# A change to a kernel

A Trainium2 kernel in raw Bass. Each change is traced through the code before it is run; then its result is given, and at the end why.

## The inputs

From the reference program:

~~~python
D_MODEL = 1024
BATCH = 1
SEQ = 256
DEPTH = 2
CHUNK = 64
HEAD_DIM = 64
ATTN_WIDTH = D_MODEL // 2
RWKV_WIDTH = D_MODEL - ATTN_WIDTH
N_Q_HEADS = ATTN_WIDTH // HEAD_DIM
N_KV_HEADS = 2
GQA_GROUP = N_Q_HEADS // N_KV_HEADS
KV_WIDTH = N_KV_HEADS * HEAD_DIM
WINDOW = 128
WINDOW_CHUNKS = WINDOW // CHUNK
N_RWKV_HEADS = RWKV_WIDTH // HEAD_DIM
DECAY_LORA = max(32, int(round(1.8 * D_MODEL ** 0.5 / 32)) * 32)
AAA_LORA = max(32, int(round(1.8 * D_MODEL ** 0.5 / 32)) * 32)
GATE_LORA = max(32, int(round(0.6 * D_MODEL ** 0.8 / 32)) * 32)
RWKV_LNX_EPS = 64e-5
PEER_HEADS = 8
PEER_TOPK = 16
N_SUBKEYS = 128
N_EXPERTS = N_SUBKEYS * N_SUBKEYS
PEER_HALF = 128
PEER_TOKEN_BLOCK = 128
PLE_DIM = 256
NORM_EPS = 1e-6
NEG_INF = -1e30
OFF_Q = 0
OFF_K = OFF_Q + ATTN_WIDTH
OFF_V = OFF_K + KV_WIDTH
OFF_RWKV = OFF_V + KV_WIDTH
RWKV_IN = 3 * RWKV_WIDTH + DECAY_LORA + AAA_LORA + GATE_LORA
IN_WIDTH = OFF_RWKV + RWKV_IN
kernel_name = "hybrid_swa_rwkv7_peer_block"
~~~

The reference program's inputs, by name, type and shape:

~~~text
x: float32 [1, 256, 1024]
p: float32 [2, 1, 256, 256]
norm_mix: float32 [2, 1024]
w_in: float32 [2, 1024, 2592]
b_in: float32 [2, 2592]
attn_sinks: float32 [2, 8]
attn_out_norm: float32 [2, 512]
rwkv_mu: float32 [2, 1824]
rwkv_w0: float32 [2, 512]
rwkv_w_up: float32 [2, 64, 512]
rwkv_a0: float32 [2, 512]
rwkv_a_up: float32 [2, 64, 512]
rwkv_g_up: float32 [2, 160, 512]
rwkv_k_k: float32 [2, 512]
rwkv_k_a: float32 [2, 512]
rwkv_r_k: float32 [2, 8, 64]
rwkv_lnx_w: float32 [2, 512]
rwkv_lnx_b: float32 [2, 512]
w_out: float32 [2, 1024, 1024]
norm_ffn: float32 [2, 1024]
peer_wq: float32 [2, 1024, 2048]
peer_keys: float32 [2, 2, 128, 128]
peer_u: float32 [2, 16384, 1024]
peer_v: float32 [2, 16384, 1024]
norm_ple: float32 [2, 1024]
ple_proj: float32 [2, 256, 1024]
ple_gate: float32 [2, 1024, 1024]
norm_final: float32 [1024]
~~~

## The kernel

This version passes the check below. Parts that the changes do not touch are left out, as marked.

~~~python
from contextlib import ExitStack
import numpy as np
import concourse.bass as bass
from concourse import mybir
F32 = mybir.dt.float32
F32R = mybir.dt.float32r
BF16 = mybir.dt.bfloat16
U32 = mybir.dt.uint32
ALU = mybir.AluOpType
ACT = mybir.ActivationFunctionType
AX = mybir.AxisListType
P = 128
DEPTH, SEQ, D = 2, 256, 1024
TB = SEQ // P
KT = D // P
CHUNK, HD, NH, NKV = 64, 64, 8, 2
NCHUNK = SEQ // CHUNK
# ... lines 18 to 21 left out
QKV_TILES, T_K, T_V = 6, 4, 5
# ... lines 23 to 33 left out
RING, SLABW = 4, 2048
# ... lines 35 to 50 left out
LEVELS = 6
PT_BANKS, AOT_BANKS = (3, 0, 1, 2, 3, 0), (3, 0)
def fills(layer, n):
    per_layer = S_ALL // RING - (1 if n % RING else 0)
    return layer * per_layer + n // RING + 1
def spreads_after(e):
    if e < A_LOOP + 4:
        return [e // 2 - A_LOOP // 2] if e in (A_LOOP, A_LOOP + 2) else []
# ... lines 59 to 66 stand in the diff
        order += [(4 * g + i, 0), (4 * g + 4 + i, 1)]
    for i in range(4):
        order += [(4 * g + i, 1), (4 * g + 4 + i, 0)]
    return order
class Tile:
    def __init__(self, layer, slab, half, count, low, by_pool):
        self.layer, self.slab, self.half, self.count, self.low, self.by_pool = layer, slab, half, count, low, by_pool
def projection_tile(layer, stage, k):
    slab, first = {"in": (S_IN, 0), "out": (S_OUT, IN_TILES), "wq": (S_WQ, IN_TILES + KT), "ple": (S_PLE, N_PRE)}[stage]
    peer = stage == "ple"
    by_pool = stage == "wq" and k >= WQ_DVE
    low = layer * POOL_ALL + k - WQ_DVE if by_pool else layer * DVE_ALL + first + k + (DVE_U + DVE_V - POOL_WQ) * peer
    return Tile(layer, slab + k // 2, k % 2, layer * N_ALL + first + k + 2 * NSUB * peer, low, by_pool)
def hybrid_encoder(nc, x, w_slabs, peer_slabs, vecs, consts, p_t, g_final, out):
    with ExitStack() as ctx:
        def sem(name):
            return ctx.enter_context(nc.semaphore(name))
        first = (nc.sbuf_base + 31) // 32 * 8
        def place(name, at, shape, dt=F32):
            return nc.alloc_sbuf_tensor_at(name, [P] + shape, dt, offset=4 * (first + at))
# ... lines 87 to 94 left out
        stat = place("stat", 19168, [256])
# ... lines 96 to 98 left out
        R = M + 8192
# ... lines 100 to 107 left out
        prods = place("prods", R + 2048, [TB * NH, 4, CHUNK])
# ... lines 109 to 115 left out
        kmod = place("kmod", M + 6144, [4, SEQ])
        rnorm = place("rnorm", M + 7168, [4, SEQ])
        bvec = place("bvec", M + 8192, [4, SEQ])
        rkprod = place("rkprod", M + 9216, [4, SEQ])
        Mt = place("Mt", R + 6144, [2, TB * NH, CHUNK])
        X = place("X", R + 8192, [TB * NH, CHUNK])
# ... lines 122 to 129 stand in the diff
        lg0 = place("lg0", R + 10240, [NH, P])
        lg1 = place("lg1", R + 11264, [NH, 2 * P])
        PT0 = place("PT0", R + 13312, [NH, P])
        PT1 = place("PT1", R + 14336, [NH, 2, P])
        wcum = place("wcum", R + 10240, [4, SEQ])
        ar = place("ar", R + 11264, [4, TB, 2, P])
        bt = place("bt", R + 13312, [4, SEQ])
        kt = place("kt", R + 14336, [4, SEQ])
        vtok = place("vtok", R + 15360, [TB, 512])
        btok = place("btok", R + 16384, [TB, 512])
        ktok = place("ktok", R + 17408, [TB, 512])
        avec = place("avec", R + 17408, [4, SEQ])
# ... lines 142 to 148 stand in the diff
        xg_s = place("xg_s", R + 23552, [2, SEQ])
        GA = place("GA", R, [HELD, SEQ])
        WH = place("WH", R + 16384, [2, SEQ], F32R)
        WL = place("WL", R + 16896, [2, SEQ], F32R)
        hot1 = place("hot1", R + 17408, [2, GROUP, NSUB], BF16)
        hot2 = place("hot2", R + 18432, [2, 3, GROUP, QT], BF16)
# ... lines 155 to 174 left out
        PS = ctx.enter_context(nc.psum_tensor("PS", [P, 8, 512], F32))
        ident = cst[:, K_ID:K_ID + P]
        ones2 = cst[:, K_ONES:K_ONES + P]
        iota = cst[:, K_IOTA:K_IOTA + NSUB]
        iota16 = cst[:, K_IOTA16:K_IOTA16 + TOPK]
        ssq, rstd = stat[:, 0:2], stat[:, 2:4]
        amax, anm, arow, asink, aden = (stat[:, 8 + 16 * i:24 + 16 * i] for i in range(5))
        gmean, gvar = stat[:, 96:112], stat[:, 112:128]
# ... lines 183 to 188 stand in the diff
        filled = [sem(f"filled{i}") for i in range(RING)]
        part_hi, low_dve, low_pool, part_used = (sem(n) for n in ("part_hi", "low_dve", "low_pool", "part_used"))
        zeros_made = sem("zeros_made")
        sumsq, rms, xn_ready, xT_ps, hT_hi, hT_lo = (sem(n) for n in ("sumsq", "rms", "xn_ready", "xT_ps", "hT_hi", "hT_lo"))
        x_ready = sem("x_ready")
        bq_ready, in_evac, mixed = (sem(n) for n in ("bq_ready", "in_evac", "mixed"))
        vtA_ps, vtA_ready, sc_ps, lg_made, nm_ready, p_ready = (sem(n) for n in ("vtA_ps", "vtA_ready", "sc_ps", "lg_made", "nm_ready", "p_ready"))
        pT_ps, pT_ready, pv_ps, ao_ready, ao_ssq, ao_ms, ao_rms, ao_normed, aoT_ps, yTa_hi, yTa_ready = (
            sem(n) for n in ("pT_ps", "pT_ready", "pv_ps", "ao_ready", "ao_ssq", "ao_ms", "ao_rms", "ao_normed", "aoT_ps", "yTa_hi", "yTa_ready"))
        lora_in, lora_ps, gates_ready, g_ready = (sem(n) for n in ("lora_in", "lora_ps", "gates_ready", "g_ready"))
        kk_ready = sem("kk_ready")
        sqk_ready, kss_ps, kss_max, knorm, csum_ready, decay_ready = (
            sem(n) for n in ("sqk_ready", "kss_ps", "kss_max", "knorm", "csum_ready", "decay_ready"))
        rk_ready, bonus_ps, bonus_ready, bkt_ready, tok_ps, tok_ready = (
# ... lines 203 to 210 stand in the diff
        bd_ready, bexp_ready, slot_ready, slot_ps, slot_T = (sem(n) for n in ("bd_ready", "bexp_ready", "slot_ready", "slot_ps", "slot_T"))
        parts_made, repeated = sem("parts_made"), sem("repeated")
        is_i2_made, hots_made, spread_ps, gated = (sem(n) for n in ("is_i2_made", "hots_made", "spread_ps", "gated"))
        ga_ready, w_hi, w_lo, peer_ps = (sem(n) for n in ("ga_ready", "w_hi", "w_lo", "peer_ps"))
        sgm_ready, ple_sum = (sem(n) for n in ("sgm_ready", "ple_sum"))
        out_ready, out_done = sem("out_ready"), sem("out_done")
        dve_step, act_step, pool_step = sem("dve_step"), sem("act_step"), sem("pool_step")
        block = ctx.enter_context(nc.Block())
        def raw(slab, part):
            return ring[:, slab % RING, part * D:(part + 1) * D]
# ... lines 221 to 225 left out
        def _(sp):
# ... lines 227 to 229 left out
            def load(layer, n, src):
                sp.dma_start(ring[:, n % RING, :], src).then_inc(filled[n % RING], 16)
# ... lines 232 to 284 left out
        def _(pool):
# ... lines 286 to 289 left out
            def link(ins):
                steps[0] += 1
                ins.then_inc(pool_step, 1)
                pool.wait_ge(pool_step, steps[0])
            def norm(r):
                for tb in range(TB):
                    pool.wait_ge(sumsq, TB * r + tb + 1)
                    link(pool.tensor_scalar(rstd[:, tb:tb + 1], ssq[:, tb:tb + 1], EPS, None, ALU.add))
                    pool.tensor_tensor(rstd[:, tb:tb + 1], rstd[:, tb:tb + 1], minus_half, ALU.pow).then_inc(rms, 1)
            for L in range(DEPTH):
# ... lines 300 to 305 stand in the diff
                    pool.wait_ge(prod_ready, 8 * L + 2 * g + 2)
                    for lv in range(2):
                        pool.tensor_tensor(Mt[:, lv, 4 * g:4 * g + 4], prods[:, 4 * g:4 * g + 4, 0], level(lv, 4), ALU.mult).then_inc(mt_ready, 1)
                for lv in range(2, LEVELS):
                    if lv == 2:
                        pool.wait_ge(xm_ready, 4 * LEVELS * L + 4)
                    else:
                        pool.wait_ge(m_ps, 4 * (LEVELS - 1) * L + 4 * (lv - 2))
                    pool.tensor_tensor(Mt[:, lv % 2], prods[:, :, 0], level(lv, 16), ALU.mult).then_inc(mt_ready, 1)
                norm(3 * L + 1)
                for k in range(WQ_DVE, HC):
# ... lines 317 to 319 left out
                    pool.tensor_tensor(low[:, b], raw(tile.slab, tile.half), high[:, b].bitcast(F32), ALU.subtract).then_inc(low_pool, 1)
                def split_tile(half, place, count, j):
                    pool.wait_ge(part_hi, count + 1)
                    b = (c0[L] + j) % DEEP
                    pool.tensor_tensor(low[:, b], ring[:, place, half * D:(half + 1) * D], high[:, b].bitcast(F32), ALU.subtract).then_inc(low_pool, 1)
# ... lines 325 to 330 left out
        def _(act):
            steps = [0]
            def link(ins):
                steps[0] += 1
                ins.then_inc(act_step, 1)
                act.wait_ge(act_step, steps[0])
            def split(tile):
                if tile.count >= DEEP:
                    act.wait_ge(part_used, tile.count - DEEP + 1)
                act.wait_ge(filled[tile.slab % RING], 16 * fills(tile.layer, tile.slab))
                act.copy(high[:, tile.count % DEEP], raw(tile.slab, tile.half)).then_inc(part_hi, 1)
            def norm(r, gain, meanwhile=None):
                for tb in range(TB):
# ... lines 344 to 347 left out
                    act.activation(xn[:, tb], xres[:, tb], ACT.Square, scale=D ** -0.5, accum_out=ssq[:, tb:tb + 1]).then_inc(sumsq, 1)
# ... lines 349 to 352 left out
                for k in range(KT):
                    act.wait_ge(xT_ps, 4 * r + k // 2 + 1)
                    act.activation(hTh[:, k], PS[:, k // 2, (k % 2) * SEQ:(k % 2 + 1) * SEQ], ACT.Identity, scale=gain[:, k:k + 1]).then_inc(hT_hi, 1)
            for L in range(DEPTH):
# ... lines 357 to 368 left out
                if L == 0:
                    act.wait_ge(in_p, 16)
                    act.copy(pTh[:], praw[:]).then_inc(p_hi, 1)
                def exps(tb):
# ... lines 373 to 377 left out
                    act.activation(asink[:, tb * NH:(tb + 1) * NH], asink[:, tb * NH:(tb + 1) * NH], ACT.Exp).then_inc(p_ready, 1)
                def evacuate_pT(n):
                    act.wait_ge(pT_ps, 6 * L + n + 1)
                    src = PS[:, PT_BANKS[n]]
                    if n < 2:
                        act.copy(PT0[:, 4 * n:4 * n + 4], src.rearrange("p (a b) -> p a b", a=4)).then_inc(pT_ready, 1)
                    else:
                        act.copy(PT1[:, 2 * (n - 2):2 * (n - 1)], src.rearrange("p (a c b) -> p a c b", a=2, c=2)).then_inc(pT_ready, 1)
                for m in range(IN_TILES):
                    tile = projection_tile(L, "in", m)
                    act.wait_ge(part_used, tile.count + 1)
                    src = PS[:, 4 + m % 4, 0:SEQ]
                    if m == 0:
                        act.wait_ge(bq_ready, L + 1)
                    if m < T_K:
                        act.activation(aT[:, m], src, ACT.Identity, bias=bq8[:, m:m + 1], scale=HD ** -0.5).then_inc(in_evac, 1)
                    else:
                        dst = aT[:, m] if m < QKV_TILES else fpad[:, m - QKV_TILES, 1:SEQ + 1]
                        act.activation(dst, src, ACT.Identity, bias=V[:, C_BIN + m:C_BIN + m + 1]).then_inc(in_evac, 1)
                    if m + 4 < IN_TILES:
                        split(projection_tile(L, "in", m + 4))
                    if m == 8:
                        act.wait_ge(vtA_ps, L + 1)
                        act.copy(vtA[:], PS[:, 0, 0:TB * P]).then_inc(vtA_ready, 1)
# ... lines 402 to 410 left out
                    elif m == 17:
                        act.wait_ge(ao_ready, TB * (L + 1))
                        for tb in range(TB):
                            act.activation(PS[:, 1 + tb], ao[:, tb], ACT.Square, accum_out=assq[:, tb:tb + 1]).then_inc(ao_ssq, 1)
                for k in range(4):
                    act.wait_ge(aoT_ps, 2 * L + k // 2 + 1)
                    act.activation(hTh[:, k], PS[:, AOT_BANKS[k // 2], (k % 2) * SEQ:(k % 2 + 1) * SEQ], ACT.Identity, scale=V[:, C_AN + k:C_AN + k + 1]).then_inc(yTa_hi, 1)
                act.wait_ge(mixed, L + 1)
                for t in range(4):
                    ins = act.activation(sqk[:, t], fm[:, 4 + t], ACT.Square, scale=V[:, C_KK + t:C_KK + t + 1])
# ... lines 421 to 423 left out
                act.activation(rnorm[:], rnorm[:], ACT.Sqrt).then_inc(knorm, 1)
# ... lines 425 to 433 left out
                ins.then_inc(gates_ready, 1)
                act.wait_ge(lora_ps, 3 * L + 3)
                act.copy(gT[:], PS[:, 4:6].rearrange("p a (b c) -> p (a b) c", b=2)).then_inc(g_ready, 1)
                act.wait_ge(csum_ready, 2 * L + 1)
                act.activation(wcum[:], csum[:], ACT.Exp, scale=-EXP_MINUS_HALF).then_inc(decay_ready, 1)
                act.activation(winv[:], csum[:], ACT.Exp, scale=EXP_MINUS_HALF).then_inc(decay_ready, 1)
# ... lines 440 to 446 stand in the diff
                    for g in range(4 if lv else 0):
                        act.wait_ge(m_ps, 4 * ((LEVELS - 1) * L + lv - 1) + g + 1)
                        act.copy(PX[:, 4 * g:4 * g + 4], four(PS[:, g, 0:4 * CHUNK])).then_inc(px_ready, 1)
                    if lv == LEVELS - 1:
                        continue
                    for g in range(4):
                        act.wait_ge(x_ps, 4 * ((LEVELS - 1) * L + lv) + g + 1)
                        act.copy(X[:, 4 * g:4 * g + 4], four(PS[:, 4 + g, 0:4 * CHUNK])).then_inc(x_made, 1)
# ... lines 455 to 477 stand in the diff
                for n in range(2):
                    act.wait_ge(yg_ready, 2 * L + n + 1)
                    act.copy(hTh[:, 4 + 2 * n:6 + 2 * n], ytmp[:, 2 * n:2 * n + 2]).then_inc(yTr_hi, 1)
                split(projection_tile(L, "out", KT - 1))
                for k in range(4):
                    split(projection_tile(L, "wq", k))
                norm(3 * L + 1, V[:, C_GFFN:C_GFFN + KT])
                def scores_out(m):
                    act.wait_ge(psc_ps, HC * L + m + 1)
                    act.copy(sc[:, :, m], PS[:, m % 4, 0:SEQ].rearrange("p (a b) -> p a b", a=TB)).then_inc(psc_ready, 1)
                for m in range(HC):
                    tile = projection_tile(L, "wq", m)
                    act.wait_ge(part_used, tile.count + 1)
                    act.copy(qT[:, m], PS[:, 4 + m % 4, 0:SEQ]).then_inc(q_ready, 1)
                    if m + 4 < HC:
                        split(projection_tile(L, "wq", m + 4))
# ... lines 494 to 496 left out
                def split_tile(count, j, place, half, fill):
                    act.wait_ge(part_used, c0[L] + count - DEEP + 1)
                    act.wait_ge(filled[place], fill)
                    act.copy(high[:, (c0[L] + j) % DEEP], ring[:, place, half * D:(half + 1) * D]).then_inc(part_hi, 1)
# ... lines 501 to 508 left out
                def split_w(s, place, j, v_before):
                    act.wait_ge(part_used, c0[L] + 1 + v_before)
                    act.copy(WH[:, j % 2:j % 2 + 1], GA[:, bass.ds(place, 1)]).then_inc(w_hi, 1)
                g0 = NGROUPS * NQ * L
                def repeat(g, group, b):
# ... lines 514 to 516 left out
                    act.copy(repeats[:, b], decoded[:, :, tokens].unsqueeze(3).broadcast_to([P, 5, GROUP, REP])).then_inc(repeated, 1)
# ... lines 518 to 531 left out
                for e in range(A_SECOND // 8 * 8, A_LOOP):
                    if e == A_SECOND:
                        exponentials(1)
                    if e == A_TOP:
                        act.wait_ge(slot_ps, L + 1)
                        act.copy(decoded[:, 0:2], PS[:, 4].rearrange("p (a b) -> p a b", a=2))
                        act.copy(gate_T[:], PS[:, 5, 0:SEQ]).then_inc(slot_T, 1)
# ... lines 539 to 629 left out
        def _(dve):
            steps = [0]
            def link(ins):
                steps[0] += 1
                ins.then_inc(dve_step, 1)
                dve.wait_ge(dve_step, steps[0])
            def split(tile):
                dve.wait_ge(part_hi, tile.count + 1)
                b = tile.count % DEEP
                dve.tensor_tensor(low[:, b], raw(tile.slab, tile.half), high[:, b].bitcast(F32), ALU.subtract).then_inc(low_dve, 1)
            def norm(r, gain, meanwhile=None):
                for tb in range(TB):
                    dve.wait_ge(rms, TB * r + tb + 1)
                    dve.tensor_scalar(xn[:, tb], xres[:, tb], rstd[:, tb:tb + 1], None, ALU.mult).then_inc(xn_ready, 1)
                if meanwhile:
                    meanwhile()
                for k in range(KT):
                    dve.wait_ge(hT_hi, KT * r + k // 2 * 2 + 2)
                    dve.scalar_tensor_tensor(hTl[:, k], PS[:, k // 2, (k % 2) * SEQ:(k % 2 + 1) * SEQ], gain[:, k:k + 1],
                                             hTh[:, k].bitcast(F32), ALU.mult, ALU.subtract).then_inc(hT_lo, 1)
            def bc(col, n):
                return col.unsqueeze(2).broadcast_to([P, col.shape[1], n])
            for L in range(DEPTH):
# ... lines 653 to 668 left out
                dve.tensor_scalar(bq8, V[:, C_BIN:C_BIN + T_K], HD ** -0.5, None, ALU.mult).then_inc(bq_ready, 1)
# ... lines 670 to 673 left out
                def logits(tb, h0, h1, banks):
                    nk = P * (tb + 1)
                    dist = cst[:, K_DIST1:K_DIST1 + nk] if tb else cst[:, K_DIST0:K_DIST0 + nk]
                    for h in range(h0, h1):
                        at, per = (h - h0) * nk, 512 // nk
                        src = PS[:, banks[(h - h0) // per], at % 512:at % 512 + nk]
# ... lines 680 to 687 left out
                for m in range(IN_TILES):
# ... lines 689 to 711 left out
                    elif m == 16:
                        for tb in range(TB):
# ... lines 714 to 718 left out
                            dve.tensor_tensor(ao[:, tb].rearrange("p (h d) -> p h d", h=NH),
                                              PS[:, 1 + tb].rearrange("p (h d) -> p h d", h=NH),
                                              bc(aden[:, c], HD), ALU.mult).then_inc(ao_ready, 1)
                    elif m == 18:
                        dve.wait_ge(ao_ssq, TB * (L + 1))
                        dve.tensor_scalar(assq, assq, 1.0 / 512, EPS, ALU.mult, ALU.add).then_inc(ao_ms, 1)
# ... lines 725 to 756 left out
                dve.wait_ge(decay_ready, 3 * (L + 1))
                v8 = lambda t: t[:].rearrange("p a (b c) -> p (a b) c", b=TB)
                dve.tensor_tensor(bt[:], bvec[:], winv[:], ALU.mult)
                dve.tensor_tensor(kt[:], kmod[:], winv[:], ALU.mult).then_inc(bkt_ready, 1)
                arv = ar[:].rearrange("p a b c d -> p (a b) c d")
                dve.scalar_tensor_tensor(arv[:, :, 0], v8(kk), -1.0, v8(wprev), ALU.mult, ALU.mult)
                dve.tensor_tensor(arv[:, :, 1], fm[:, 0:4].rearrange("p a (b c) -> p (a b) c", b=TB), v8(wcum), ALU.mult).then_inc(bkt_ready, 1)
                dve.wait_ge(bonus_ps, L + 1)
                dve.tensor_tensor(bonus_v[:], PS[:, 6:8].rearrange("p a (b c) -> p (a b) c", b=2), fm[:, 8:12], ALU.mult).then_inc(bonus_ready, 1)
                pm = cst[:, K_PMASK:K_PMASK + 2 * CHUNK].unsqueeze(1).unsqueeze(1).broadcast_to([P, 2, 2, 2 * CHUNK])
                eye = cst[:, K_EYE:K_EYE + CHUNK].unsqueeze(1).broadcast_to([P, 4, CHUNK])
                four = lambda a: a.rearrange("p (a b) -> p a b", a=4)
                def first_inverse(g):
                    dve.wait_ge(mt_ready, 12 * L + 2 * g + 1)
                    dve.tensor_tensor(XT[:, 4 * g:4 * g + 4], Mt[:, 0, 4 * g:4 * g + 4], eye, ALU.add).then_inc(xm_ready, 1)
                for n in range(8):
                    dve.wait_ge(prod_ps, 8 * L + n + 1)
                    s = 4 * (n // 2) + n % 2
                    ins = dve.tensor_tensor(prods[:, s:s + 3:2].rearrange("p s (k j) b -> p s k (j b)", k=2),
                                            PS[:, n].rearrange("p (s k j) -> p s k j", s=2, k=2), pm, ALU.mult)
                    ins.then_inc(prod_ready, 1)
                    if n >= 3 and n % 2:
                        first_inverse(n // 2 - 1)
                first_inverse(3)
                for lv in range(1, LEVELS):
                    for g in range(4):
# ... lines 783 to 836 stand in the diff
                    for t in range(2 * n, 2 * n + 2):
                        ins = dve.tensor_scalar(ytmp[:, t], PS[:, 4 + n, (t % 2) * SEQ:(t % 2 + 1) * SEQ],
                                                V[:, C_LNW + t:C_LNW + t + 1], V[:, C_LNB + t:C_LNB + t + 1], ALU.mult, ALU.add)
                    link(ins)
                    link(dve.tensor_tensor(ytmp[:, ts], ytmp[:, ts], bonus_v[:, ts], ALU.add))
                    dve.tensor_tensor(ytmp[:, ts], ytmp[:, ts], gT[:, ts], ALU.mult).then_inc(yg_ready, 1)
                for n in range(2):
                    dve.wait_ge(yTr_hi, 2 * L + n + 1)
                    ks = slice(4 + 2 * n, 6 + 2 * n)
                    dve.tensor_tensor(hTl[:, ks], ytmp[:, 2 * n:2 * n + 2], hTh[:, ks].bitcast(F32), ALU.subtract).then_inc(yTr_ready, 1)
                split(projection_tile(L, "out", KT - 1))
                for k in range(3):
                    split(projection_tile(L, "wq", k))
                dve.wait_ge(part_used, projection_tile(L, "out", KT - 1).count + 1)
                for n in range(4):
                    s = slice((n % 2) * 512, (n % 2 + 1) * 512)
                    ins = dve.tensor_tensor(xres[:, n // 2, s], xres[:, n // 2, s], PS[:, n], ALU.add)
# ... lines 854 to 856 left out
                norm(3 * L + 1, V[:, C_GFFN:C_GFFN + KT], lambda: split(projection_tile(L, "wq", 3)))
                def split_tile(count, j, place, half):
                    dve.wait_ge(part_hi, c0[L] + 1 + count)
                    b = (c0[L] + j) % DEEP
                    dve.tensor_tensor(low[:, b], ring[:, place, half * D:(half + 1) * D], high[:, b].bitcast(F32), ALU.subtract).then_inc(low_dve, 1)
# ... lines 862 to 876 left out
                for m0 in range(0, HC, 4):
                    dve.wait_ge(psc_ready, HC * L + m0 + 4)
                    part = lambda r: sc[:, r // 4, m0 + r % 4]
                    top16(TB * 4, part, lambda r, k: topv[:, r // 4, m0 + r % 4, k], lambda r, k: topi[:, r // 4, m0 + r % 4, k])
                for tb in range(TB):
# ... lines 882 to 889 left out
                    dve.tensor_tensor(s3, bestv[:], bestv[:, :, 0:1].broadcast_to([P, PH, TOPK]), ALU.subtract).then_inc(bd_ready, 1)
# ... lines 891 to 902 left out
                    dve.tensor_tensor(s3, s3, bc(gsum, TOPK), ALU.mult).then_inc(slot_ready, 1)
# ... lines 904 to 909 left out
                def one_hots(g, b, chunk):
# ... lines 911 to 914 left out
                    dve.tensor_tensor(is_i2[:, b].rearrange("p t (a c) -> p t a c", c=REP),
                                      iotas[:, QT // REP * chunk:QT // REP * (chunk + 1)].unsqueeze(1).broadcast_to([P, GROUP, QT // REP, REP]),
                                      repeats[:, b, 1].unsqueeze(2).broadcast_to([P, GROUP, QT // REP, REP]), ALU.is_equal).then_inc(is_i2_made, 1)
# ... lines 918 to 921 left out
                    dve.tensor_tensor(hot2[:, b].rearrange("p q t (a c) -> p q t a c", c=REP),
                                      is_i2[:, b].rearrange("p t (a c) -> p t a c", c=REP).unsqueeze(1).broadcast_to([P, 3, GROUP, QT // REP, REP]),
                                      repeats[:, b, 2:5].unsqueeze(3).broadcast_to([P, 3, GROUP, QT // REP, REP]), ALU.mult).then_inc(hots_made, 1)
                def apply_gates(g, group, b, chunk):
                    dve.wait_ge(spread_ps, g0 + 1 + g)
                    acts = GA[:, chunk % 2 * QT:chunk % 2 * QT + QT, bass.ds(GROUP * group, GROUP)]
                    dve.tensor_tensor(acts, acts, PS[:, 4 + b, 0:GROUP * QT].rearrange("p (t i) -> p i t", t=GROUP), ALU.mult).then_inc(gated, 1)
# ... lines 929 to 1020 left out
            for tb in range(TB):
                dve.wait_ge(rms, TB * 3 * DEPTH + tb + 1)
                dve.scalar_tensor_tensor(obuf[:, tb], xres[:, tb], rstd[:, tb:tb + 1], gfin[:], ALU.mult, ALU.mult).then_inc(out_ready, 1)
        @block.tensor
        def _(pe):
            mm = pe.matmul
# ... lines 1027 to 1062 left out
            for L in range(DEPTH):
                V = vec[:, L]
                norm(3 * L)
                def scores(tb, h0, h1, banks):
                    nk = P * (tb + 1)
                    for h in range(h0, h1):
                        r = slice(64 * (h // 4), 64 * (h // 4) + 64)
                        at, per = (h - h0) * nk, 512 // nk
# ... lines 1071 to 1136 left out
                for t in range(4):
                    ins = mm(PS[:, t // 2, (t % 2) * SEQ:(t % 2 + 1) * SEQ], w[0:64, t * P:(t + 1) * P], xw_t[0:64], start=True, stop=True)
                ins.then_inc(lora_ps, 1)
                for t in range(4):
                    ins = mm(PS[:, 2 + t // 2, (t % 2) * SEQ:(t % 2 + 1) * SEQ], w[64:128, t * P:(t + 1) * P], fm[64:128, T_LORA], start=True, stop=True)
                ins.then_inc(lora_ps, 1)
                pe.wait_ge(lora_in, 2 * (L + 1))
                for t in range(4):
                    dst = PS[:, 4 + t // 2, (t % 2) * SEQ:(t % 2 + 1) * SEQ]
                    mm(dst, w[:, 512 + t * P:512 + (t + 1) * P], xg_s[:, 0], start=True, stop=False)
                    ins = mm(dst, w[0:32, 1024 + t * P:1024 + (t + 1) * P], xg_s[0:32, 1], start=False, stop=True)
# ... lines 1148 to 1150 left out
                for n in range(2):
                    ins = mm(PS[:, 6 + n], ones2, rkprod[:, 2 * n:2 * n + 2].rearrange("p a b -> p (a b)"), start=True, stop=True)
                ins.then_inc(bonus_ps, 1)
                pe.wait_ge(gates_ready, 2 * (L + 1))
                pe.wait_ge(g_ready, L + 1)
                for n, src in enumerate((fm[:, 8:12], bt, kt)):
# ... lines 1157 to 1168 stand in the diff
                    else:
# ... lines 1170 to 1185 stand in the diff
                        for g in (0, 2):
                            pe.wait_ge(mt_ready, 12 * L + (2 * g + 4 if lv == 1 else 7 + lv))
                            pe.wait_ge(x_made, 4 * ((LEVELS - 1) * L + lv - 1) + g + 2)
                            for s, c in two_groups(g):
# ... lines 1190 to 1195 stand in the diff
                                ins = mm(PS[half(c), s // 4, columns(s)], PX[half(c), s], XT[half(c), s], start=True, stop=True)
                                if (s, c) in ((4 * g + 3, 1), (4 * g + 7, 0)):
                                    ins.then_inc(xpt_ps, 1)
                    if lv == LEVELS - 1:
                        continue
                    for g in (0, 2):
                        pe.wait_ge(xm_ready, 4 * (LEVELS * L + lv) + g + 2)
                        for s, c in two_groups(g):
                            ins = mm(PS[half(c), 4 + s // 4, columns(s)], XT[half(c), s], ident[half(c), half(c)], start=True, stop=True)
                            if (s, c) in ((4 * g + 3, 1), (4 * g + 7, 0)):
# ... lines 1206 to 1253 stand in the diff
                    token_rows(L, "out", 4 + 2 * n, hTh[:, ks], hTl[:, ks], 2, 0, first=False, last=n == 1)
                norm(3 * L + 1)
                def key_scores(m):
                    pe.wait_ge(q_ready, HC * L + m + 1)
                    if m >= 4:
                        pe.wait_ge(psc_ready, HC * L + m - 3)
                    keys = V[:, C_KEYS + (m % 2) * NSUB:C_KEYS + (m % 2 + 1) * NSUB]
                    for tb in range(TB):
                        ins = mm(PS[:, m % 4, tb * P:(tb + 1) * P], qT[:, m, tb * P:(tb + 1) * P], keys, start=True, stop=True)
# ... lines 1263 to 1271 left out
                for n in range(4):
                    mm(PS[:, n], zeros[:], cst[:, 0:512], start=True, stop=False, skip_group_check=True)
# ... lines 1274 to 1316 left out
                for c in range(3):
                    for tb in range(TB):
                        at = (c % 2) * SEQ + tb * P
# ... lines 1320 to 1355 left out
    row, col = s % CHUNK, np.arange(CHUNK)[None, :]
# ... lines 1357 to 1360 left out
    for lv in range(LEVELS):
# ... lines 1362 to 1372 left out
def lay_out(a):
# ... lines 1374 to 1388 left out
    def cols(v):
        return v.reshape(-1, P).T
    slabs, vecs, peer = [], [], []
    for L in range(DEPTH):
# ... lines 1393 to 1406 left out
        pairs = lambda m: m.reshape(-1, 2, P, D).transpose(0, 2, 1, 3).reshape(-1, P, SLABW)
# ... lines 1408 to 1431 left out
~~~

## The check

Each version is built for the chip and then run in the instruction-level simulator with its race detector on. The run must end, and the outputs must be finite and agree with the reference within bounds. A version can fail by a data race, a semaphore race, a deadlock, NaN or inf, wrong values, a read of memory that it has not written, or a refusal by the build. The simulator fills memory that was never written with NaN and refuses most reads of bytes that still belong to an earlier tile. The race detector takes semaphore waits and drains, with what follows from them, as order. Queue order serves between TensorE's matmuls and transposes, except in the row-tile case below; on another engine it does not order a compute instruction's write after an earlier compute instruction's read, whatever the distance. It also counts as data races, when nothing orders them, two engines on one PSUM bank and 32-partition quadrant, reads included; two matmuls from different row tiles of one tiling mode into one bank and quadrant; and two Pool instructions in which different Q7 cores both read or both write the same 16 partitions, the cores being counted from each operand's start partition. A wait on an engine's compute instruction covers its earlier compute instructions. Most reads of SBUF or PSUM bytes last written under another tensor's name are refused, padding included.

## Change 1, to the kernel above

~~~diff
--- before.py
+++ after.py
@@ -59,8 +59,14 @@
     i, j = divmod(e - A_LOOP - 4, 4)
     g = 6 * i + 2 + 3 * j // 2
     return [g, g + 1] if j % 2 else [g]
-def slot_of(tb, h, c):
-    return (tb if c == 0 else 1 - tb) * NH + h
+def half(c):
+    return slice(64 * c, 64 * c + 64)
+def side(h, c):
+    return (c + h) % 2
+def skewed(h):
+    return h // 2 if h % 2 == 0 else (h // 2 + 2) % 4
+SCAN_ORDER = (0, 1, 2, 3, 5, 4, 7, 6)
+B_SA, B_Y, B_RHS, B_ST = 0, 2, 4, 6
 def two_groups(g):
     order = []
     for i in range(4):
@@ -122,8 +128,8 @@
         PX = place("PX", R + 9216, [TB * NH, CHUNK])
         XT = place("XT", R + 21504, [TB * NH, CHUNK])
         ytok = place("ytok", R, [TB, 512])
-        rhs = place("rhs", R + 1024, [512])
-        sa = place("sa", R + 1536, [512])
+        rhs = place("rhs", R + 1024, [4, HD])
+        sa = place("sa", R + 1536, [4, HD])
         yc = place("yc", R + 6144, [TB, 512])
         ysq = place("ysq", R + 7168, [TB, 512])
         ytmp = place("ytmp", R + 8192, [4, SEQ])
@@ -142,7 +148,7 @@
         bonus_v = place("bonus_v", R + 18432, [4, SEQ])
         gT = place("gT", R + 19456, [4, SEQ])
         aT = place("aT", R + 20480, [6, SEQ])
-        ST = place("ST", R + 20480, [2, 4, P])
+        ST = place("ST", R + 20480, [2, 4, HD])
         vtA = place("vtA", R + 22016, [TB, P])
         ao = place("ao", R + 22272, [TB, 512])
         xw_t = place("xw_t", R + 23296, [SEQ])
@@ -183,6 +189,7 @@
         assq, arstd = stat[:, 128:130], stat[:, 130:132]
         gsum = stat[:, 136:144]
         bq8 = stat[:, 144:148]
+        wend = stat[:, 160:176].rearrange("p (c k) -> p c k", c=NCHUNK)
         minus_half, ahead = stat[:, 148:149], stat[:, 149:150]
         junk = PS
         in_x0, in_x1, in_c, in_c2, in_v, in_p, in_g, p_hi, p_lo = (sem(n) for n in ("in_x0", "in_x1", "in_c", "in_c2", "in_v", "in_p", "in_g", "p_hi", "p_lo"))
@@ -203,8 +210,8 @@
             sem(n) for n in ("rk_ready", "bonus_ps", "bonus_ready", "bkt_ready", "tok_ps", "tok_ready"))
         prod_ps, prod_ready, mt_ready, m_ps, xm_ready, px_ready, xpt_ps, x_ps, x_made = (
             sem(n) for n in ("prod_ps", "prod_ready", "mt_ready", "m_ps", "xm_ready", "px_ready", "xpt_ps", "x_ps", "x_made"))
-        rhs_ps, rhs_ready, sa_ps, sa_ready, y_ps, y_ready, st_ps, st_ready = (
-            sem(n) for n in ("rhs_ps", "rhs_ready", "sa_ps", "sa_ready", "y_ps", "y_ready", "st_ps", "st_ready"))
+        rhs_ps, rhs_ready, sa_ps, sa_ready, y_ps, y_ready, st_ps, st_ready, wend_ready = (
+            sem(n) for n in ("rhs_ps", "rhs_ready", "sa_ps", "sa_ready", "y_ps", "y_ready", "st_ps", "st_ready", "wend_ready"))
         yc_ready, ysq_ready, yv_ready, ystd, yn_ready, yT_ps, yg_ready, yTr_hi, yTr_ready = (
             sem(n) for n in ("yc_ready", "ysq_ready", "yv_ready", "ystd", "yn_ready", "yT_ps", "yg_ready", "yTr_hi", "yTr_ready"))
         q_ready, psc_ps, psc_ready = (sem(n) for n in ("q_ready", "psc_ps", "psc_ready"))
@@ -300,6 +307,11 @@
                 norm(3 * L)
                 pool.wait_ge(ao_ms, L + 1)
                 pool.tensor_tensor(arstd, assq, minus_half.broadcast_to([P, TB]), ALU.pow).then_inc(ao_rms, 1)
+                pool.wait_ge(decay_ready, 3 * L + 1)
+                ends = wcum[:].rearrange("p t (c s) -> p c t s", c=NCHUNK)[:, :, :, CHUNK - 1]
+                pool.tensor_copy(wend[0:64], ends[0:64])
+                pool.tensor_copy(wend[64:128, :, 0:2], ends[64:128, :, 2:4])
+                pool.tensor_copy(wend[64:128, :, 2:4], ends[64:128, :, 0:2]).then_inc(wend_ready, 1)
                 pool.wait_ge(in_c2, 16)
                 level = lambda lv, n: cst[:, K_LMASK + lv * CHUNK:K_LMASK + (lv + 1) * CHUNK].unsqueeze(1).broadcast_to([P, n, CHUNK])
                 for g in range(4):
@@ -440,7 +452,7 @@
                 act.wait_ge(csum_ready, 2 * L + 2)
                 act.activation(wprev[:], cprev[:], ACT.Exp, scale=-EXP_MINUS_HALF).then_inc(decay_ready, 1)
                 for n, dst in enumerate((vtok, btok, ktok)):
-                    act.wait_ge(tok_ps, 3 * L + n + 1)
+                    act.wait_ge(tok_ps, 2 * (3 * L + n + 1))
                     act.copy(dst[:], PS[:, 2 * n:2 * n + 2]).then_inc(tok_ready, 1)
                 four = lambda a: a.rearrange("p (a b) -> p a b", a=4)
                 for lv in range(LEVELS):
@@ -455,23 +467,25 @@
                     if lv:
                         split(projection_tile(L, "out", lv - 1))
                 act.activation(ahead, zeros[:, 0:1], ACT.Sqrt)
-                def square(tb):
-                    act.wait_ge(yc_ready, TB * L + tb + 1)
-                    act.activation(ysq[:, tb], yc[:, tb], ACT.Square, scale=HD ** -0.5).then_inc(ysq_ready, 1)
-                def root(tb):
-                    act.wait_ge(yv_ready, TB * L + tb + 1)
-                    act.activation(gvar[:, tb * NH:(tb + 1) * NH], gvar[:, tb * NH:(tb + 1) * NH], ACT.Sqrt).then_inc(ystd, 1)
+                quarter = lambda v, c: v[:, c // 2, (c % 2) * 256:(c % 2 + 1) * 256]
+                def square(c):
+                    act.wait_ge(yc_ready, NCHUNK * L + c + 1)
+                    act.activation(quarter(ysq, c), quarter(yc, c), ACT.Square, scale=HD ** -0.5).then_inc(ysq_ready, 1)
+                def root(c):
+                    act.wait_ge(yv_ready, NCHUNK * L + c + 1)
+                    act.activation(gvar[:, 4 * c:4 * c + 4], gvar[:, 4 * c:4 * c + 4], ACT.Sqrt).then_inc(ystd, 1)
                 for c in range(NCHUNK):
-                    o = 64 * (c % 2)
-                    act.wait_ge(sa_ps, NCHUNK * L + c + 1)
-                    act.copy(sa[o:o + 64], PS[o:o + 64, 1]).then_inc(sa_ready, 1)
-                    if c == NCHUNK - 1:
-                        square(0)
-                    act.wait_ge(y_ps, NCHUNK * L + c + 1)
-                    act.copy(ytok[o:o + 64, c // 2], PS[o:o + 64, 2]).then_inc(y_ready, 1)
-                root(0)
-                square(1)
-                root(1)
+                    act.wait_ge(sa_ps, 2 * (NCHUNK * L + c + 1))
+                    act.copy(sa[:].rearrange("p (a b) d -> p a (b d)", a=2), PS[:, B_SA:B_SA + 2, 0:128]).then_inc(sa_ready, 1)
+                    if c >= 1:
+                        square(c - 1)
+                    if c >= 2:
+                        root(c - 2)
+                    act.wait_ge(y_ps, 2 * (NCHUNK * L + c + 1))
+                    act.copy(quarter(ytok, c).rearrange("p (a b) -> p a b", a=2), PS[:, B_Y:B_Y + 2, 0:128]).then_inc(y_ready, 1)
+                root(NCHUNK - 2)
+                square(NCHUNK - 1)
+                root(NCHUNK - 1)
                 split(projection_tile(L, "out", 4))
                 for k in range(5, KT - 1):
                     split(projection_tile(L, "out", k))
@@ -783,54 +797,57 @@
                         gs = slice(4 * g, 4 * g + 4)
                         dve.wait_ge(xpt_ps, 4 * ((LEVELS - 1) * L + lv - 1) + g + 1)
                         dve.tensor_tensor(XT[:, gs], XT[:, gs], four(PS[:, g, 0:4 * CHUNK]), ALU.add).then_inc(xm_ready, 1)
-                    if lv >= 2:
+                    if 2 <= lv < LEVELS - 1:
                         split(projection_tile(L, "out", lv - 2))
-                link(dve.memset(ST[:], 0.0))
-                def group_norm(tb, part):
-                    cs = slice(tb * NH, (tb + 1) * NH)
-                    y8, yc8 = (v[:, tb].rearrange("p (h d) -> p h d", h=NH) for v in (ytok, yc))
+                def group_norm(c, part):
+                    cs = slice(4 * c, 4 * c + 4)
+                    y4, yc4, ysq4 = (v[:, c // 2, (c % 2) * 256:(c % 2 + 1) * 256].rearrange("p (h d) -> p h d", h=4) for v in (ytok, yc, ysq))
                     if part == 0:
-                        dve.wait_ge(y_ready, NCHUNK * L + 2 * (tb + 1))
-                        link(dve.tensor_reduce(gmean[:, cs], y8, AX.X, ALU.add))
+                        dve.wait_ge(y_ready, NCHUNK * L + c + 1)
+                        link(dve.tensor_reduce(gmean[:, cs], y4, AX.X, ALU.add))
                         link(dve.tensor_scalar(gmean[:, cs], gmean[:, cs], -1.0 / HD, None, ALU.mult))
-                        dve.tensor_tensor(yc8, y8, bc(gmean[:, cs], HD), ALU.add).then_inc(yc_ready, 1)
+                        dve.tensor_tensor(yc4, y4, bc(gmean[:, cs], HD), ALU.add).then_inc(yc_ready, 1)
                     elif part == 1:
-                        dve.wait_ge(ysq_ready, TB * L + tb + 1)
-                        link(dve.tensor_reduce(gvar[:, cs], ysq[:, tb].rearrange("p (h d) -> p h d", h=NH), AX.X, ALU.add))
+                        dve.wait_ge(ysq_ready, NCHUNK * L + c + 1)
+                        link(dve.tensor_reduce(gvar[:, cs], ysq4, AX.X, ALU.add))
                         dve.tensor_scalar(gvar[:, cs], gvar[:, cs], LNX_EPS, None, ALU.add).then_inc(yv_ready, 1)
                     else:
-                        dve.wait_ge(ystd, TB * L + tb + 1)
+                        dve.wait_ge(ystd, NCHUNK * L + c + 1)
                         link(dve.reciprocal(gvar[:, cs], gvar[:, cs]))
-                        dve.tensor_tensor(yc8, yc8, bc(gvar[:, cs], HD), ALU.mult).then_inc(yn_ready, 1)
+                        dve.tensor_tensor(yc4, yc4, bc(gvar[:, cs], HD), ALU.mult).then_inc(yn_ready, 1)
+                dve.wait_ge(wend_ready, L + 1)
                 for c in range(NCHUNK):
-                    o = 64 * (c % 2)
-                    dve.wait_ge(rhs_ps, NCHUNK * L + c + 1)
-                    dve.tensor_copy(rhs[o:o + 64], PS[o:o + 64, 0]).then_inc(rhs_ready, 1)
+                    dve.wait_ge(rhs_ps, 2 * (NCHUNK * L + c + 1))
+                    dve.tensor_copy(rhs[:].rearrange("p (a b) d -> p a (b d)", a=2), PS[:, B_RHS:B_RHS + 2, 0:128]).then_inc(rhs_ready, 1)
+                    if c == 0:
+                        split(projection_tile(L, "out", LEVELS - 3))
+                    if c >= 1:
+                        group_norm(c - 1, 0)
+                    if c >= 2:
+                        group_norm(c - 2, 1)
                     if c == NCHUNK - 1:
                         break
-                    dve.wait_ge(st_ps, (NCHUNK - 1) * L + c + 1)
-                    for b in range(2):
-                        hr = slice(64 * b, 64 * b + 64)
-                        src = PS[hr, 3, 0:4 * HD].rearrange("p (a b) -> p a b", a=4)
-                        wend = wcum[hr, :, 64 * c + 63:64 * c + 64].broadcast_to([64, 4, HD])
-                        state = ST[hr, c % 2, :, hr]
-                        if c:
-                            link(dve.tensor_tensor(state, ST[hr, (c - 1) % 2, :, hr], src, ALU.add))
-                            ins = dve.tensor_tensor(state, state, wend, ALU.mult)
-                        else:
-                            ins = dve.tensor_tensor(state, src, wend, ALU.mult)
-                    ins.then_inc(st_ready, 1)
-                    if c == 2:
-                        group_norm(0, 0)
-                group_norm(0, 1)
-                group_norm(1, 0)
+                    dve.wait_ge(st_ps, 2 * ((NCHUNK - 1) * L + c + 1))
+                    pairs = lambda v: v.rearrange("p (a b) d -> p a b d", a=2)
+                    state = pairs(ST[:, c % 2])
+                    gain = PS[:, B_ST:B_ST + 2, 0:128].rearrange("p a (b d) -> p a b d", b=2)
+                    decay = wend[:, c].rearrange("p (a b) -> p a b", a=2).unsqueeze(3).broadcast_to([P, 2, 2, HD])
+                    if c:
+                        link(dve.tensor_tensor(state, pairs(ST[:, (c - 1) % 2]), gain, ALU.add))
+                        dve.tensor_tensor(state, state, decay, ALU.mult).then_inc(st_ready, 1)
+                    else:
+                        dve.tensor_tensor(state, gain, decay, ALU.mult).then_inc(st_ready, 1)
                 group_norm(0, 2)
-                group_norm(1, 1)
+                group_norm(2, 1)
                 group_norm(1, 2)
+                group_norm(3, 0)
+                group_norm(2, 2)
+                group_norm(3, 1)
+                group_norm(3, 2)
                 split(projection_tile(L, "out", 4))
                 for k in range(5, KT - 1):
                     split(projection_tile(L, "out", k))
-                dve.wait_ge(yT_ps, L + 1)
+                dve.wait_ge(yT_ps, 2 * (L + 1))
                 dve.wait_ge(g_ready, L + 1)
                 for n in range(2):
                     ts = slice(2 * n, 2 * n + 2)
@@ -1157,12 +1174,16 @@
                     if n == 1:
                         keep_warm(2, 4)
                         pe.wait_ge(bkt_ready, 2 * L + 1)
-                    for tb in range(TB):
+                    for c, swap in ((0, 0), (0, 1), (1, 0), (1, 1)):
                         for t in range(4):
-                            ins = pe.transpose(PS[:, 2 * n + tb, t * P:(t + 1) * P], src[:, t, tb * P:(tb + 1) * P], ident)
-                    ins.then_inc(tok_ps, 1)
+                            for tb in range(TB):
+                                e = tb ^ swap
+                                h, r = 2 * t + e, half(e)
+                                ins = mm(PS[half(side(h, c)), 2 * n + tb, h * HD:(h + 1) * HD], src[r, t, tb * P + 64 * c:tb * P + 64 * c + 64],
+                                         ident[r, r], start=True, stop=True)
+                                if c and swap and t == 3:
+                                    ins.then_inc(tok_ps, 1)
                 pe.wait_ge(bkt_ready, 2 * (L + 1))
-                half = lambda c: slice(64 * c, 64 * c + 64)
                 for g in range(4):
                     if g < 3:
                         pe.wait_ge(tok_ready, 3 * L + g + 1)
@@ -1170,16 +1191,34 @@
                         pe.wait_ge(bonus_ready, L + 1)
                     for k in range(2):
                         for q, src in enumerate((bt, kt)):
-                            for odd, c in ((0, 0), (1, 1), (0, 1), (1, 0)):
+                            for odd, c in ((0, 0), (1, 0), (0, 1), (1, 1)):
                                 s = 4 * g + odd + 2 * k
-                                h, tb = s % NH, s // NH if c == 0 else 1 - s // NH
-                                r = half(h % 2)
-                                ins = mm(PS[half(c), 2 * g + odd, 256 * k + 128 * q:256 * k + 128 * (q + 1)], src[r, h // 2, tb * P + 64 * c:tb * P + 64 * c + 64],
+                                h, tb = s % NH, s // NH
+                                r = half(odd)
+                                ins = mm(PS[half(side(h, c)), 2 * g + odd, 256 * k + 128 * q:256 * k + 128 * (q + 1)], src[r, h // 2, tb * P + 64 * c:tb * P + 64 * c + 64],
                                          ar[r, h // 2, tb, :, half(c)], start=True, stop=True)
-                                if k == 1 and q == 1 and (odd, c) in ((0, 1), (1, 0)):
+                                if k == 1 and q == 1 and c == 1:
                                     ins.then_inc(prod_ps, 1)
                 def columns(s):
                     return slice(CHUNK * (s % 4), CHUNK * (s % 4 + 1))
+                def scan(bank, c, left, right, start, stop, done=None):
+                    for n, h in enumerate(SCAN_ORDER):
+                        o = (skewed(h) % 2) * HD
+                        out = half(h % 2) if bank == B_ST else half(side(h, c))
+                        ins = mm(PS[out, bank + skewed(h) // 2, o:o + HD], left(h), right(h), start=start and h // 2 % 2 == 0, stop=stop,
+                                 skip_group_check=True)
+                        if done is not None and n >= 6:
+                            ins.then_inc(done, 1)
+                at = lambda h, c: half(side(h, c))
+                token = lambda v, c: lambda h: v[at(h, c), c // 2, h * HD:(h + 1) * HD]
+                product = lambda q, c: lambda h: prods[at(h, c), c // 2 * NH + h, q]
+                column = lambda v, c: lambda h: v[at(h, c), skewed(h)]
+                state = lambda c: lambda h: ST[half(h % 2), (c - 1) % 2, skewed(h)]
+                decayed = lambda q, c: lambda h: ar[half(h % 2), h // 2, c // 2, q, half(c % 2)]
+                def values(c):
+                    scan(B_RHS, c, product(2, c), token(vtok, c), True, c == 0, None if c else rhs_ps)
+                def new_state(c):
+                    scan(B_ST, c, token(ktok, c), token(vtok, c), True, False)
                 pe.wait_ge(prod_ready, 8 * (L + 1))
                 for lv in range(LEVELS):
                     if lv:
@@ -1190,6 +1229,9 @@
                                 ins = mm(PS[half(c), s // 4, columns(s)], Mt[half(c), lv % 2, s], X[half(c), s], start=True, stop=True)
                                 if (s, c) in ((4 * g + 3, 1), (4 * g + 7, 0)):
                                     ins.then_inc(m_ps, 1)
+                        if lv == LEVELS - 1:
+                            values(0)
+                            new_state(0)
                         for g in (0, 2):
                             pe.wait_ge(px_ready, 4 * ((LEVELS - 1) * L + lv - 1) + g + 2)
                             for s, c in two_groups(g):
@@ -1206,48 +1248,37 @@
                                 ins.then_inc(x_ps, 1)
                 pe.wait_ge(xm_ready, 4 * LEVELS * (L + 1))
                 for c in range(NCHUNK):
-                    tb, o = c // 2, 64 * (c % 2)
-                    rows, cols = slice(o, o + 64), slice(o, o + 64)
                     if c:
                         pe.wait_ge(st_ready, (NCHUNK - 1) * L + c)
-                    for t in range(4):
-                        if c:
-                            mm(PS[rows, 0, t * P:(t + 1) * P], ar[:, t, tb, 0, cols], ST[:, (c - 1) % 2, t], start=True, stop=False)
-                        for h in (2 * t, 2 * t + 1):
-                            ins = mm(PS[rows, 0, h * HD:(h + 1) * HD], prods[rows, slot_of(tb, h, c % 2), 2], vtok[rows, tb, h * HD:(h + 1) * HD],
-                                     start=c == 0, stop=c == 0 or h % 2 == 1)
-                    ins.then_inc(rhs_ps, 1)
+                        scan(B_RHS, c, decayed(0, c), state(c), False, True, rhs_ps)
+                        if c < NCHUNK - 1:
+                            new_state(c)
+                        pe.wait_ge(y_ready, NCHUNK * L + c)
+                    scan(B_Y, c, product(3, c), token(vtok, c), True, False)
                     pe.wait_ge(rhs_ready, NCHUNK * L + c + 1)
-                    for h in range(NH):
-                        ins = mm(PS[rows, 1, h * HD:(h + 1) * HD], XT[rows, slot_of(tb, h, c % 2)], rhs[rows, h * HD:(h + 1) * HD], start=True, stop=True)
-                    ins.then_inc(sa_ps, 1)
+                    scan(B_SA, c, lambda h: XT[at(h, c), c // 2 * NH + h], column(rhs, c), True, True, sa_ps)
+                    if c:
+                        scan(B_Y, c, decayed(1, c), state(c), False, False)
+                    if c < NCHUNK - 1:
+                        values(c + 1)
                     pe.wait_ge(sa_ready, NCHUNK * L + c + 1)
                     if c < NCHUNK - 1:
-                        for h in range(NH):
-                            hr = slice(64 * (h % 2), 64 * (h % 2) + 64)
-                            dst = PS[hr, 3, (h // 2) * HD:(h // 2 + 1) * HD]
-                            mm(dst, btok[rows, tb, h * HD:(h + 1) * HD], sa[rows, h * HD:(h + 1) * HD], start=True, stop=False)
-                            ins = mm(dst, ktok[rows, tb, h * HD:(h + 1) * HD], vtok[rows, tb, h * HD:(h + 1) * HD], start=False, stop=True)
-                        ins.then_inc(st_ps, 1)
-                    if c:
-                        pe.wait_ge(y_ready, NCHUNK * L + c)
-                    for t in range(4):
-                        if c:
-                            mm(PS[rows, 2, t * P:(t + 1) * P], ar[:, t, tb, 1, cols], ST[:, (c - 1) % 2, t], start=True, stop=False)
-                        for h in (2 * t, 2 * t + 1):
-                            dst = PS[rows, 2, h * HD:(h + 1) * HD]
-                            mm(dst, prods[rows, slot_of(tb, h, c % 2), 1], sa[rows, h * HD:(h + 1) * HD], start=c == 0, stop=False)
-                            ins = mm(dst, prods[rows, slot_of(tb, h, c % 2), 3], vtok[rows, tb, h * HD:(h + 1) * HD], start=False, stop=c == 0 or h % 2 == 1)
-                    ins.then_inc(y_ps, 1)
-                def transpose_y(tb):
-                    pe.wait_ge(yn_ready, TB * L + tb + 1)
-                    for t in range(4):
-                        ins = pe.transpose(PS[:, 4 + t // 2, (t % 2) * SEQ + tb * P:(t % 2) * SEQ + (tb + 1) * P], yc[:, tb, t * P:(t + 1) * P], ident)
-                    return ins
+                        scan(B_ST, c, token(btok, c), column(sa, c), False, True, st_ps)
+                    scan(B_Y, c, product(1, c), column(sa, c), False, True, y_ps)
+                def transpose_y(tb, done=None):
+                    pe.wait_ge(yn_ready, NCHUNK * L + 2 * tb + 2)
+                    for c in (2 * tb, 2 * tb + 1):
+                        for n, h in enumerate((0, 5, 2, 7, 1, 4, 3, 6)):
+                            r, t = half(side(h, c)), h // 2
+                            o = (c % 2) * 256 + skewed(h) * HD
+                            ins = mm(PS[half(h % 2), 4 + t // 2, (t % 2) * SEQ + c * CHUNK:(t % 2) * SEQ + (c + 1) * CHUNK], yc[r, tb, o:o + HD],
+                                     ident[r, r], start=True, stop=True)
+                            if done is not None and c % 2 and n >= 6:
+                                ins.then_inc(done, 1)
                 transpose_y(0)
                 pe.wait_ge(y_ready, NCHUNK * (L + 1))
                 token_rows(L, "out", 0, hTh, hTl, 4, 0, last=False)
-                transpose_y(1).then_inc(yT_ps, 1)
+                transpose_y(1, yT_ps)
                 for n in range(2):
                     pe.wait_ge(yTr_ready, 2 * L + n + 1)
                     ks = slice(4 + 2 * n, 6 + 2 * n)
~~~

### Trace

1. The hunks, in order.
- Helpers: `slot_of` goes. `half`, `side(h, c) = (c + h) % 2`, `skewed`, `SCAN_ORDER` and bases B_SA 0, B_Y 2, B_RHS 4, B_ST 6 (two banks each) arrive.
- Placement: `rhs` and `sa` become [4, 64] and `ST` becomes [2, 4, 64]. `wend` is `stat[:, 160:176]`, with new semaphore `wend_ready`.
- Pool: three copies from `wcum` into `wend`, placed before the `Mt` loop.
- ACT: `tok_ps` is counted in twos, and `square`, `root`, `sa` and `ytok` go per chunk.
- DVE: per-chunk `group_norm`, two-bank reads, and `wend` in the state update.
- PE: token transposes as 64x64 matmuls, product placement by `side`, `scan`, an early `values(0)`/`new_state(0)`, a rewritten chunk loop and `transpose_y`.

2. Helper values. `skewed` for heads 0..7 is 0, 2, 1, 3, 2, 0, 3, 1. In `SCAN_ORDER` the bank offsets `skewed // 2` run 0,1,0,1,0,1,0,1. Bank offset 0 holds heads 0, 2 (even half) and 5, 7 (odd half). `start` is kept only for `h // 2 % 2 == 0`, that is heads 0, 1, 5, 4: one per bank and half, the first issued there. Does a start erase a neighbour's open group? The Trainium skill (PSUM) says a first matmul clears the bits of the bank on the quadrants it writes. Heads 2, 3, 7, 6 then find clear bits and overwrite. This closes.

3. Sizes and layout. `rhs` and `sa` shrink from 512 to 256 words, and `ST` from 1024 to 512. `stat` has 256 columns, and 160:176 meets no printed neighbour (148:150 is the last). For `wend`, odd heads have skewed index (t + 2) % 4. `wend[64:128, :, 0:2]` from `ends[64:128, :, 2:4]` gives t = 2, 3 at indices 0, 1, which fits heads 5 and 7. Values are right.

4. Pool copies against their source. `pool.wait_ge(decay_ready, 3 * L + 1)` follows the ACT instruction that makes `wcum`. DVE waits `wend_ready` at L + 1 before its loop, and the third copy's increment covers the earlier two. Operands are SBUF, so Pool may touch them.

5. Pool copies against neighbouring Pool work. Under the check, cores are counted from each operand's start partition. `pool.tensor_copy(wend[64:128, :, 0:2], ends[64:128, :, 2:4])` starts at partition 64, so partitions 64-79 belong to the first core. The following `pool.tensor_tensor(Mt[:, lv, 4 * g:4 * g + 4], ...)` starts at 0, so partitions 64-79 belong to the fifth core. Does a wait lie between? The waits are `in_c2` at 16, an input load, and `prod_ready` at 8L + 2, raised by DVE from `prod_ps`. Neither follows `wend_ready`; DVE takes that only later, after the inverse levels. The copies have no `link`. The Trainium skill (GPSIMD) says consecutive Pool instructions are no barrier between cores. Different cores thus both read and both write partitions 64-127 with nothing ordering the two instructions. If the rule is taken only for common bytes, this pair escapes, since `wend` and `Mt` differ. This finding stands subject to that reading.

6. PE token transposes. Row tile is `r = half(e)`, output half is `side(h, c) = (c + e) % 2`, bank is `2 * n + tb`. For n = 0:
- (c, swap) = (0, 0): tb 0, e 0: bank 0, row tile 0, half 0; tb 1, e 1: bank 1, row tile 1, half 1.
- (0, 1): tb 0, e 1: bank 0, row tile 1, half 1; tb 1, e 0: bank 1, row tile 0, half 0.
- (1, 0): tb 0, e 0: bank 0, row tile 0, half 1; tb 1, e 1: bank 1, row tile 1, half 0.

So bank 0, partitions 64-127 takes row tile 1 at (0, 1), t = 3, and row tile 0 at (1, 0), t = 0, with one matmul between and no wait. Both are 64x64, one tiling mode. Can queue order serve? Not across row tiles. The skill's PSUM page also says different row tiles may not access one bank at the same time and that software must synchronise them. This is a data race under the stated rule, met in layer 0 for n = 0. `tok_ps` is raised by the last two matmuls only, so it separates nothing inside the loop.

7. Products. Bank `2 * g + odd` is always fed by row tile `odd`, so the two halves of a bank come from one row tile. `prod_ps` gets two increments per g, one per bank, matching 8L + n + 1. Closes.

8. Early scan at lv 5. `values(0)` writes banks 4, 5 and `new_state(0)` banks 6, 7. ACT's last reads there end before `x_made`, waited for both g values just above. Row tile equals output half for c = 0. Closes.

9. RHS and state over chunks. For c = 1, `values(1)` uses row tile side(0, 1) = 1 into half 1 for head 0; the later `decayed(0, 1)` uses row tile 0 into half 1. Between them is `st_ready` at 1, from DVE after both `st_ps` increments, on B_ST matmuls of both row tiles issued after `values(1)`. So that pair is ordered. `new_state(1)` follows the same wait. Closes.

10. Y over chunks, c = 1. `scan(B_Y, c, product(3, c), ...)` writes head 0 from row tile 1 into bank 2, half 1. Then `wait_ge(rhs_ready, 2)` covers only `rhs_ps`, raised before that scan. The SA scan follows, then `scan(B_Y, c, decayed(1, c), ...)` writes head 0 from row tile 0 into the same bank and half. No wait covers the first Y scan. Afterwards `sa_ready` covers SA, issued before the decayed scan, and `product(1, 1)` returns to row tile 1. Both borders lack order, and again at c = 3. At c = 2 row tile equals half, so it is clean. A second instance of the same race, here on an accumulation.

11. `transpose_y(0)`. For c = 0, head 2 goes from row tile 0 to bank 4, half 0; for c = 1, head 0 goes from row tile 1 to bank 4, half 0. The only wait, `yn_ready`, stands before both. A third instance.

12. Remaining counts. ACT waits `y_ps` at 2(4L + c + 1), met by two increments per chunk. DVE waits `yT_ps` at 2(L + 1), met by two from `transpose_y(1, yT_ps)`. `yc_ready`, `ysq_ready`, `yv_ready`, `ystd` and `yn_ready` each rise four times a layer, in chunk order. ACT's `root(c - 2)` at c = 2 needs `yv_ready` 1, from `group_norm(0, 1)`, which needs `square(0)` done at c = 1. No cycle appears.

13. Weighing. Space, counts and values hold. The unordered writes from different row tiles of step 6 come first and exist on every schedule, with steps 10 and 11 repeating them; step 5 adds a possible Pool race. The forecast is a data race at the token transposes.

Verdict before the run: it fails with a data race (chance of passing: 17 in 100).

### Result

The version failed with a data race.

~~~text
PsumBankConflict: PSUM bank conflict (core 0): PE WRITE(PS) and the earlier PE WRITE(PS) both use PSUM bank 0, partitions 64-95, and nothing orders them: the earlier instruction is PE instruction #633 and engine PE is only synchronized with PE instructions through #616. PSUM collision: two Tensor Engine matmuls from different row tiles (stationary operands at SBUF partitions 64 and 0, tiling mode 64x64) write the same PSUM bank quadrant (partitions 64-127 and 64-127) without ordering. The PE array runs different row tiles of one tiling mode concurrently; on trn2 this is NRT error 1004 (PSUM_COLLISION) at 4 or more fp32 columns per matmul and silently wrong sums at 1-2 columns.
Prior Instruction I-9835 :  PE Matmult out=[dt.float32@PS_set+262592:[[4096, 64], [1, 64]]] in=[dt.float32@cst_53_set+103488:[[1616, 64], [1, 64]], dt.float32@fm_67_set+248576:[[3840, 64], [1, 64]]] start_tensor_calc=True stop_tensor_calc=True tile_size=(64, 64) tile_position=(64, 64) 
Current Instruction I-9837 :  PE Matmult out=[dt.float32@PS_set+262144:[[4096, 64], [1, 64]]] in=[dt.float32@cst_53_set:[[1616, 64], [1, 64]], dt.float32@fm_67_set+2112:[[3840, 64], [1, 64]]] start_tensor_calc=True stop_tensor_calc=True tile_size=(64, 64) tile_position=(0, 64) 
~~~

## Trying a fix

Step 6 found it: instruction #633, I-9835, writes head 7 from partition 64; I-9837 writes head 0 from partition 0, into bank 0's upper half. Steps 10 and 11 repeat it. The patch gives row tiles separate banks or waits, and orders step 5's Pool pair.

~~~diff
--- before.py
+++ after.py
@@ -313,4 +313,5 @@
                 pool.tensor_copy(wend[64:128, :, 0:2], ends[64:128, :, 2:4])
                 pool.tensor_copy(wend[64:128, :, 2:4], ends[64:128, :, 0:2]).then_inc(wend_ready, 1)
+                pool.wait_ge(wend_ready, L + 1)
                 pool.wait_ge(in_c2, 16)
                 level = lambda lv, n: cst[:, K_LMASK + lv * CHUNK:K_LMASK + (lv + 1) * CHUNK].unsqueeze(1).broadcast_to([P, n, CHUNK])
@@ -454,5 +455,6 @@
                 for n, dst in enumerate((vtok, btok, ktok)):
                     act.wait_ge(tok_ps, 2 * (3 * L + n + 1))
-                    act.copy(dst[:], PS[:, 2 * n:2 * n + 2]).then_inc(tok_ready, 1)
+                    by_parity = dst[:].rearrange("p a (t q) -> p (a t) q", t=4).rearrange("p t (e d) -> p e t d", e=2)
+                    act.copy(by_parity, PS[:, 2 * n:2 * n + 2].rearrange("p e (t d) -> p e t d", d=HD)).then_inc(tok_ready, 1)
                 four = lambda a: a.rearrange("p (a b) -> p a b", a=4)
                 for lv in range(LEVELS):
@@ -853,5 +855,6 @@
                     ts = slice(2 * n, 2 * n + 2)
                     for t in range(2 * n, 2 * n + 2):
-                        ins = dve.tensor_scalar(ytmp[:, t], PS[:, 4 + n, (t % 2) * SEQ:(t % 2 + 1) * SEQ],
+                        ins = dve.tensor_scalar(ytmp[:, t].rearrange("p (b e s) -> p b e s", b=2, e=2),
+                                                PS[:, 4:6, t * P:(t + 1) * P].rearrange("p e (b s) -> p b e s", b=2),
                                                 V[:, C_LNW + t:C_LNW + t + 1], V[:, C_LNB + t:C_LNB + t + 1], ALU.mult, ALU.add)
                     link(ins)
@@ -1180,5 +1183,6 @@
                                 e = tb ^ swap
                                 h, r = 2 * t + e, half(e)
-                                ins = mm(PS[half(side(h, c)), 2 * n + tb, h * HD:(h + 1) * HD], src[r, t, tb * P + 64 * c:tb * P + 64 * c + 64],
+                                o = (4 * tb + t) * HD
+                                ins = mm(PS[half(side(h, c)), 2 * n + e, o:o + HD], src[r, t, tb * P + 64 * c:tb * P + 64 * c + 64],
                                          ident[r, r], start=True, stop=True)
                                 if c and swap and t == 3:
@@ -1251,13 +1255,12 @@
                     if c:
                         pe.wait_ge(st_ready, (NCHUNK - 1) * L + c)
+                        pe.wait_ge(y_ready, NCHUNK * L + c)
+                        scan(B_Y, c, decayed(1, c), state(c), True, False)
                         scan(B_RHS, c, decayed(0, c), state(c), False, True, rhs_ps)
                         if c < NCHUNK - 1:
                             new_state(c)
-                        pe.wait_ge(y_ready, NCHUNK * L + c)
-                    scan(B_Y, c, product(3, c), token(vtok, c), True, False)
                     pe.wait_ge(rhs_ready, NCHUNK * L + c + 1)
+                    scan(B_Y, c, product(3, c), token(vtok, c), c == 0, False)
                     scan(B_SA, c, lambda h: XT[at(h, c), c // 2 * NH + h], column(rhs, c), True, True, sa_ps)
-                    if c:
-                        scan(B_Y, c, decayed(1, c), state(c), False, False)
                     if c < NCHUNK - 1:
                         values(c + 1)
@@ -1272,5 +1275,5 @@
                             r, t = half(side(h, c)), h // 2
                             o = (c % 2) * 256 + skewed(h) * HD
-                            ins = mm(PS[half(h % 2), 4 + t // 2, (t % 2) * SEQ + c * CHUNK:(t % 2) * SEQ + (c + 1) * CHUNK], yc[r, tb, o:o + HD],
+                            ins = mm(PS[half(h % 2), 4 + c % 2, t * P + tb * CHUNK:t * P + (tb + 1) * CHUNK], yc[r, tb, o:o + HD],
                                      ident[r, r], start=True, stop=True)
                             if done is not None and c % 2 and n >= 6:
~~~

Token banks now go by head parity and `transpose_y` banks by chunk parity, so each half keeps one row tile. The decayed Y scan precedes the RHS increments, and `rhs_ready` then orders it before the products. Semaphore counts and space stay the same. New risks are the permuted copies and the earlier `y_ready` wait, whose producers need nothing later. A fault in left-out lines, hidden by the early stop, remains possible; passing is still more likely than not. Chance of passing: 77 in 100.

The patched version passed the check.

The patched version passed, which confirms the bank and order changes as a whole; it was not run on a chip. The patch cures the reported fault and keeps the change. It adds order: `product(3, c)` now follows `rhs_ready`, the decayed RHS scan waits for `y_ready`, and Pool waits on `wend_ready`. No run tested that last wait, or the mends for steps 10 and 11, alone.

## Why change 1 failed

The rule that decides the case stands in the check and on the Trainium skill's PSUM page: queue order does not serve across row tiles of one tiling mode in one bank and quadrant. The fault is real on a chip too: the page measured error 1004 at 4 or more fp32 columns, and these matmuls write 64. The earlier kernel's full 128-row `pe.transpose` had no row tiles to collide.

The trace in hindsight. Step 6 decided it and holds. The failing run stopped there and left steps 5, 10 and 11 unreported. The code supports each, and the patched version meets all three: the `rhs_ready` wait now covers `decayed(1, c)` before `product(3, c)`, `transpose_y` writes bank `4 + c % 2`, fed in each half by a single row tile, and a wait on `wend_ready` stands between the `wend` copies and `Mt`. Step 5 left its finding open for a pair that shares no bytes, but the check counts the 16 partitions and not the bytes: by it the pair is a data race, though no run reported it.

To carry over. Where matmuls use only part of the array's rows, tabulate row tile, bank and output quadrants for all of them, adjacent or not, and require one row tile of a tiling mode per bank and quadrant unless a wait or a drain orders the later write after the earlier one.
